# A change to a kernel

A Trainium2 kernel in raw Bass. Each change is traced through the code before it is run; then its result is given, and at the end why.

## The inputs

From the reference program:

~~~python
D_MODEL = 1024
BATCH = 1
SEQ = 512
DEPTH = 2
CHUNK = 64
N_EVEN = (DEPTH + 1) // 2
N_ODD = DEPTH // 2
LRU_WIDTH = 512
LRU_BLOCKS = 8
LRU_BLOCK = LRU_WIDTH // LRU_BLOCKS
LRU_CONV = 4
LRU_C = 8.0
SB_HEADS = 8
SB_HEAD_DIM = 64
SB_WIDTH = SB_HEADS * SB_HEAD_DIM
SB_QBLOCK = 128
EVEN_IN = 2 * LRU_WIDTH + 3 * SB_WIDTH
EVEN_MIX = LRU_WIDTH + SB_WIDTH
SW_HEADS = 16
SW_KV_HEADS = 4
SW_GROUPS = SW_HEADS // SW_KV_HEADS
SW_HEAD_DIM = 64
SW_WINDOW = 128
SW_WINDOW_CHUNKS = SW_WINDOW // CHUNK
ODD_IN = (SW_HEADS + 2 * SW_KV_HEADS) * SW_HEAD_DIM
ROPE_THETA = 10000.0
D_FF = 2816
FFN_CONV = 3
RMS_EPS = 1e-6
kernel_name = "hybrid_rglru_stickbreak_swa_convffn"
~~~

The reference program's inputs, by name, type and shape:

~~~text
x: float32 [1, 512, 1024]
positions: int32 [1, 512]
even_w_in: float32 [1, 1024, 2560]
even_conv_w: float32 [1, 4, 512]
even_conv_b: float32 [1, 512]
lru_w_a: float32 [1, 8, 64, 64]
lru_b_a: float32 [1, 8, 64]
lru_w_x: float32 [1, 8, 64, 64]
lru_b_x: float32 [1, 8, 64]
lru_lambda: float32 [1, 512]
even_w_out: float32 [1, 1024, 1024]
odd_w_qkv: float32 [1, 1024, 1536]
odd_sinks: float32 [1, 16]
odd_w_o: float32 [1, 1024, 1024]
ffn_w_up: float32 [2, 1024, 5632]
ffn_conv_w: float32 [2, 3, 5632]
ffn_conv_b: float32 [2, 5632]
ffn_w_down: float32 [2, 2816, 1024]
norm_mix_pre: float32 [2, 1024]
norm_mix_post: float32 [2, 1024]
norm_ffn_pre: float32 [2, 1024]
norm_ffn_post: float32 [2, 1024]
~~~

## The kernel

This version passes the check below. Parts that the changes do not touch are left out, as marked.

~~~python
from contextlib import ExitStack
import numpy as np
import concourse.bass as bass
from concourse import mybir
F32 = mybir.dt.float32
F32R = mybir.dt.float32r
BF16 = mybir.dt.bfloat16
I32 = mybir.dt.int32
ALU = mybir.AluOpType
ACT = mybir.ActivationFunctionType
AX = mybir.AxisListType
P = 128
T = 512
D = 1024
DT = D // P
TT = T // P
LRU = 512
LT = LRU // P
HD = 64
SB_HEADS = 8
F = 2816
FT = F // P
CHUNK = 64
NCH = T // CHUNK
KV = 4
EPS = 1e-6
SCALE = HD ** -0.5
MASKED = -1e30
RING = 3
UK = 8
DOWN_K = [(0, 8), (8, 16), (16, FT)]
N_IN, N_OUT, N_UP, N_DOWN, N_QKV = 10, 4, FT, 4 * len(DOWN_K), 6
U_IN = 0
U_OUT = [N_IN, 0]
U_UP = [U_OUT[0] + N_OUT, 0]
U_DOWN = [U_UP[0] + N_UP, 0]
U_QKV = U_DOWN[0] + N_DOWN
U_OUT[1] = U_QKV + N_QKV
U_UP[1] = U_OUT[1] + N_OUT
# ... lines 40 to 49 stand in the diff
V_ROWSF = 4 * 2 * FT
def group_of(u):
    shift = 0
    for layer in range(2):
        if u >= U_DOWN[layer] + N_DOWN:
            shift += G_SHIFT
        elif u >= U_DOWN[layer]:
# ... lines 57 to 62 stand in the diff
    for layer in range(2):
        if U_UP[layer] <= u < U_DOWN[layer]:
# ... lines 65 to 68 left out
def build(nc, io, out):
    es = ExitStack()
    def sem(name):
        return es.enter_context(nc.semaphore(name))
    base = (nc.sbuf_base + 31) // 32 * 32
    where = [base]
    def at(name, shape, dt, offset):
        return nc.alloc_sbuf_tensor_at(name, shape, dt, offset=offset)
# ... lines 77 to 93 left out
    hx_hi = place("hx_hi", [P, DT, T], F32R)
    hx_lo = place("hx_lo", [P, DT, T], F32R)
    const = place("const", [P, 4 * P + 2], F32)
    ident, ones, tri, mask = (const[:, P * i:P * i + P] for i in range(4))
# ... lines 98 to 103 left out
    narrow = place("narrow", [P, 10, 8], F32)
    std = place("std", [P, TT], F32)
    rcol = place("rcol", [P, TT], F32)
    sink = place("sink", [P, 8], F32)
    sink_row = place("sink_row", [P, 16], F32)
    rbc = place("rbc", [P, T], F32)
# ... lines 110 to 113 left out
    sumsq = place("sumsq", [P, T], F32)
    tmp0 = where[0]
    ug = place("ug", [P, T], F32)
    uv = place("uv", [P, T], F32)
    cg = place("cg", [P, T], F32)
    cv = place("cv", [P, T], F32)
    big0 = where[0]
# ... lines 121 to 127 stand in the diff
    def inbig(name, shape, dt):
        t = at(name, shape, dt, big.at_)
# ... lines 130 to 133 left out
    OFF = [0, T, 2 * T, T + (T - P)]
    yb_hi = inbig("yb_hi", [P, LT, T], F32R)
    yb_lo = inbig("yb_lo", [P, LT, T], F32R)
# ... lines 137 to 146 left out
    ya_hi = at("ya_hi", [P, LT, T], F32R, big.at_)
    lru_a = at("lru_a", [P, LT, T], F32, big.at_)
    lru_r = inbig("lru_r", [P, LT, T], F32)
    ya_lo = at("ya_lo", [P, LT, T], F32R, big.at_)
# ... lines 151 to 160 left out
    y_hi = inbig("y_hi", [P, DT, T], F32R)
    y_lo = inbig("y_lo", [P, DT, T], F32R)
# ... lines 163 to 165 left out
    kz = [inbig("kz0", [P, KV, T], F32), at("kz1", [P, KV, T], F32, tmp0)]
# ... lines 167 to 169 left out
    rp = [[inbig(f"rp0{b}", [P, T], F32) for b in range(2)]]
# ... lines 171 to 176 left out
    x_tok = at("x_tok", [P, TT, D], F32, m_at + TT * D * 4)
    last_gain = at("last_gain", [P, D], F32, tables_at)
    ps = es.enter_context(nc.psum_tensor("ps", [P, 8 * T], F32))
# ... lines 180 to 185 stand in the diff
        if N_IN <= g < N_IN + N_OUT:
            return OUT0_BANKS[g - N_IN]
        return 2 * (g % 3) if g < N_IN else 2 * ((g - N_IN) % 3)
    def half_bank(n):
        return n if n < 6 else 6 + n % 2
# ... lines 191 to 197 left out
    w_loaded = [sem(f"w_loaded{s}") for s in range(RING)]
    w_hi_done, w_lo_done, unit_done, group_evac = (sem(n) for n in (
        "w_hi_done", "w_lo_done", "unit_done", "group_evac"))
    half_mm, half_evac = sem("half_mm"), sem("half_evac")
    zeroed, consts_cast, vec_mm, vec_done, xt_mm, xt_copied = (sem(n) for n in (
        "zeroed", "consts_cast", "vec_mm", "vec_done", "xt_mm", "xt_copied"))
    hx_hi_done, hx_ready, post_t, x_new, m_first = (sem(n) for n in (
# ... lines 205 to 210 stand in the diff
    y_hi_done, y_ready = sem("y_hi_done"), sem("y_ready")
    ya_hi_done, ya_ready, yb_hi_done, yb_ready = (sem(n) for n in ("ya_hi_done", "ya_ready", "yb_hi_done", "yb_ready"))
    z_mm, abs_done, exp_done, ln_done, sp_done, sp_hi_done, sp_lo_done = (sem(n) for n in (
        "z_mm", "abs_done", "exp_done", "ln_done", "sp_done", "sp_hi_done", "sp_lo_done"))
    cum_mm, w_done, av_mm = (sem(n) for n in ("cum_mm", "w_done", "av_mm"))
    scaled, center, tapped, gelu_done, prod_done, g_hi_done, g_ready = (sem(n) for n in (
        "scaled", "center", "tapped", "gelu_done", "prod_done", "g_hi_done", "g_ready"))
    rope_sw = [[sem(f"rope_swapped{i}{b}") for b in range(2)] for i in range(2)]
    rope_raw, rope_mul, rope_done, v_shift, v_raw = (sem(n) for n in (
        "rope_raw", "rope_mul", "rope_done", "v_shift", "v_raw"))
    k_copied, kz_zeroed = sem("k_copied"), sem("kz_zeroed")
# ... lines 222 to 225 left out
    tok_sum, tok_std, tok_rms, out_done, stored = (sem(n) for n in ("tok_sum", "tok_std", "tok_rms", "out_done", "stored"))
# ... lines 227 to 230 left out
    def gain(which, layer, i):
        c = 16 * which + 8 * layer + i
        return vec[:, c:c + 1]
# ... lines 234 to 257 left out
    def _(sp_):
# ... lines 259 to 263 left out
        def load(u, src, dst=None):
# ... lines 265 to 293 left out
        for src, n in rows:
            sp_.dma_start(vrow[row:row + n, 0, :], src).then_inc(vec_in, 16)
            row += n
        for layer in range(2):
# ... lines 298 to 313 left out
        for layer in range(2):
# ... lines 315 to 354 left out
            with sp_.Fori(0, 4) as i:
                for c, (k0, k1) in enumerate(DOWN_K):
                    u = U_DOWN[layer] + c
                    slot_free(u, i, RING)
                    src = w_down[k0 * P:k1 * P, bass.ds(i * 256, 256)].rearrange("(k p) n -> p k n", p=P)
# ... lines 360 to 365 left out
        sp_.wait_ge(stored, 16 * 2 * TT)
    @block.gpsimd
    def _(pool):
        pool.memset(gate_w[:], 0.0).then_inc(zeroed, 1)
# ... lines 370 to 390 stand in the diff
            s = u % RING
# ... lines 392 to 406 stand in the diff
            act.wait_ge(first_in[n], 16)
            act.activation(w_hi[u][:, ks], w_raw[u][:, ks], ACT.Copy).then_inc(piece_signal(n, first_hi, w_hi_done), 1)
        for i in range(DT):
# ... lines 410 to 412 left out
            act.activation(hx_hi[:, i, :], x[:, i, :], ACT.Identity, scale=gain(0, 0, i)).then_inc(hx_hi_done, 1)
# ... lines 414 to 495 left out
        act.wait_ge(lru_dve, 4 + LT + 1)
# ... lines 497 to 527 stand in the diff
            act.wait_ge(scaled, f + 1)
            if i is not None or j or layer:
                act.wait_ge(prod_done, f)
            act.activation(cg[:], ug[:], ACT.Identity, scale=col(ffn_vec(layer, 2, j)), bias=col(ffn_vec(layer, 3, j))).then_inc(center, 1)
            act.wait_ge(group_evac, evacuated(g) if i is None else i * RING + evacuated(g))
# ... lines 533 to 542 left out
        def token_squares(u, mp, b):
            if b == 0:
                act.wait_ge(mtok_mm, mp + 1)
                if mp:
                    act.wait_ge(mtok_sq, TT * mp)
            else:
                act.wait_ge(unit_done, u + 1)
            for t in (2 * b, 2 * b + 1):
                c0 = T * group_banks(group_of(u)) + 256 * t
                act.activation(sq[b][:, 256 * (t % 2):256 * (t % 2) + 256], ps[:, c0:c0 + 256], ACT.Square, accum_out=narrow[:, t, mp:mp + 1]).then_inc(mtok_sq, 1)
        def ffn(layer):
# ... lines 554 to 560 left out
            for mp in range(4):
                for c in range(3):
                    u = U_DOWN[layer] + 3 * mp + c
                    v = u + 2
# ... lines 565 to 595 stand in the diff
        for k in range(2, N_QKV - 1):
            split_hi(U_QKV + k + 2)
            swap_halves(act, k, 1)
        for c in range(NCH + 2):
# ... lines 600 to 624 left out
            if c >= 2:
                d = c - 2
                act.wait_ge(o_mm, d + 1)
                act.activation(y_hi[:, :, CHUNK * d:CHUNK * d + CHUNK],
# ... lines 629 to 636 stand in the diff
        def split_lo(u, k=UK, i=None):
# ... lines 638 to 654 stand in the diff
        dve.tensor_scalar(tri_r[:], tri, -1.0, None, ALU.mult)
        dve.tensor_scalar(ones_r[:], ones, -1.0, None, ALU.mult)
        dve.tensor_copy(ident_r[:], ident)
        dve.tensor_copy(mask_r[:], mask).then_inc(consts_cast, 1)
        def first_split_lo(n):
            u, ks = first_piece(n)
# ... lines 661 to 836 left out
        dve.wait_ge(lru_dve, 4 + LT)
        dve.tensor_tensor(xc[:], xc[:], gr[:], ALU.mult).then_inc(lru_dve, 1)
        dve.wait_ge(ya_hi_done, 1)
        dve.tensor_tensor(ya_lo[:], xc[:], ya_hi[:], ALU.subtract).then_inc(ya_ready, 1)
        sb_out(SB_HEADS - 1)
        dve.wait_ge(av_mm, SB_HEADS)
# ... lines 843 to 886 stand in the diff
            b0 = group_banks(g)
# ... lines 888 to 895 stand in the diff
                        dve.wait_ge(center, 2 * f + b + 1)
                    else:
                        dve.wait_ge(tapped, 4 * f + b + 1)
                    dve.scalar_tensor_tensor(out=dst[:, s:], in0=src[:, 0:T - s], scalar=col(ffn_vec(layer, 2 - s, j + FT * b)),
                                             in1=dst[:, s:], op0=ALU.mult, op1=ALU.add).then_inc(tapped, 1)
# ... lines 901 to 930 left out
        def ffn(layer):
# ... lines 932 to 938 left out
            for mp in range(4):
                for c in range(3):
                    u = U_DOWN[layer] + 3 * mp + c
                    v = u + 2
# ... lines 943 to 959 stand in the diff
            dve.wait_ge(unit_done, u + 1)
            if i >= 2:
# ... lines 962 to 970 stand in the diff
            for b in range(2):
# ... lines 972 to 1029 left out
        for c in range(NCH):
# ... lines 1031 to 1034 left out
                sw_lo(c - 2)
            if c in (4, 5):
# ... lines 1037 to 1044 stand in the diff
        def three(dst, s_hi, s_lo, r_hi, r_lo, first, last):
            pe.matmul(dst, s_hi, r_hi, start=first, stop=False)
            pe.matmul(dst, s_hi, r_lo, start=False, stop=False)
            return pe.matmul(dst, s_lo, r_hi, start=False, stop=last)
        def unit_ready(u, i=None):
            pe.wait_ge(w_lo_done, u + 1 if i is None else i * RING + (u + 1))
        def banks_free(g, i=None):
            if i is not None:
                pe.wait_ge(group_evac, i * RING + evacuated(g - 3))
            elif g >= 3:
                q = g - 3 - G_QKV
                if 0 <= q < N_QKV - 1:
                    pe.wait_ge(rope_raw, 2 * q + 2)
                elif q == N_QKV - 1:
                    pe.wait_ge(v_raw, TT)
                else:
                    pe.wait_ge(group_evac, evacuated(g - 3))
# ... lines 1062 to 1070 stand in the diff
                    last.then_inc(m_first, 1)
            return last
        def tokens(u, b0, fill=None):
            s = u % RING
            for t in range(TT):
                dst = ps[:, T * b0 + 256 * t:T * b0 + 256 * t + 256]
# ... lines 1077 to 1079 left out
                for k in range(UK):
                    r = [w[s][:, k].rearrange("p b n -> p (b n)") for w in (w_hi, w_lo)]
                    last = three(dst, hx_hi[:, k, tt], hx_lo[:, k, tt], r[0], r[1], k == 0, k == UK - 1)
            return last
# ... lines 1084 to 1133 stand in the diff
        def turn(i):
            pe.wait_ge(x_loaded[i // 2], 16)
# ... lines 1136 to 1152 left out
        def fill_start(k):
# ... lines 1154 to 1157 left out
            if k == DT - 1:
                pe.wait_ge(xt_copied, DT)
                mean_square(0)
        def start_ready(k):
            pe.wait_ge(hx_ready, k + 1)
# ... lines 1163 to 1169 stand in the diff
            u, b = n // 2, n % 2
            dst = bank(half_bank(n))
            if n == 6:
                pe.wait_ge(rbc_done, 1)
            if n == 7:
                pe.wait_ge(std_done, 1)
# ... lines 1176 to 1222 left out
        def lru_gates():
            pe.wait_ge(gates_in, 64)
            pe.wait_ge(half_evac, 12)
            for t in range(LT):
                pe.wait_ge(xc_tap, 3 * (t + 1))
                for b in range(2):
# ... lines 1229 to 1244 stand in the diff
        half(5)
        for h in range(SB_HEADS - 1):
# ... lines 1247 to 1251 left out
            sb_cum(h)
            half(7 + 2 * h)
# ... lines 1254 to 1298 stand in the diff
                    unit(u0 + 2 + j, hx, i=i)
# ... lines 1300 to 1306 stand in the diff
                else:
                    pe.wait_ge(mtok_done, 2)
                for c, (k0, k1) in enumerate(DOWN_K):
                    u = U_DOWN[layer] + 3 * mp + c
                    unit_ready(u)
                    pe.wait_ge(g_ready, FT * layer + k1)
# ... lines 1313 to 1324 left out
                    if mp < 2 and c < 2:
                        for i in range(4 * mp + 2 * c, 4 * mp + 2 * c + 2):
                            if i >= 2:
                                pe.wait_ge(xtok_copied, i - 1)
                            for t in range(TT):
                                last = pe.transpose(bank(6 + i % 2)[:, P * t:P * t + P], x[:, i, P * t:P * t + P], ident)
# ... lines 1331 to 1338 stand in the diff
        def sw_scores(c):
# ... lines 1340 to 1342 left out
            k0 = 0 if c == 0 else CHUNK * (c - 1)
            for e in range(8):
                kv, h = e % KV, e // KV
                dst = ps[:, T * sw_banks(c) + P * e:T * sw_banks(c) + P * e + kw]
# ... lines 1347 to 1357 left out
        def sw_values(c):
            pe.wait_ge(pt_copied, 2 * (c + 1))
            if c >= 2:
                pe.wait_ge(y_ready, c - 1)
            if c == 0:
                pe.wait_ge(v_raw, TT)
            if c == 2:
# ... lines 1365 to 1371 stand in the diff
            last.then_inc(o_mm, 1)
        def first_scores():
            pe.wait_ge(kz_zeroed, 2)
# ... lines 1375 to 1420 left out
~~~

## The check

Each version is built for the chip and then run in the instruction-level simulator with its race detector on. The run must end, and the outputs must be finite and agree with the reference within bounds. A version can fail by a data race, a semaphore race, a deadlock, NaN or inf, wrong values, a read of memory that it has not written, or a refusal by the build. The simulator fills memory that was never written with NaN and refuses most reads of bytes that still belong to an earlier tile.

## Change 1, to the kernel above

~~~diff
--- before.py
+++ after.py
@@ -40,10 +40,8 @@
 U_DOWN[1] = U_UP[1] + N_UP
 N_UNITS = U_DOWN[1] + N_DOWN
 G_SHIFT = N_DOWN - 4
-def n_sums(n):
-    return DT - 1 if n % 2 == 0 else DT - 2
-def sums_before(n):
-    return sum(n_sums(i) for i in range(n))
+HALF = T // 2
+N_BOUNDARY = 3
 V_CONV = 64
 V_CONVB, V_BA, V_BX, V_LAM = V_CONV + 16, V_CONV + 20, V_CONV + 24, V_CONV + 28
 V_ROWS0 = V_LAM + 4
@@ -57,6 +55,17 @@
             return U_DOWN[layer] - shift + (u - U_DOWN[layer]) // len(DOWN_K)
     return u - shift
 G_QKV = group_of(U_QKV)
+HALVED = {U_UP[0], U_UP[0] + 1, U_QKV, U_QKV + 1, U_UP[1], U_UP[1] + 1}
+def post_squares(bi):
+    return 8 * bi
+def post_sums(bi):
+    return (0, 9, 9 + 5)[bi]
+def pre_sums(p):
+    return (DT - 1) * p
+def a_halves(bi):
+    return (0, 3, 4)[bi]
+def full_tiles(bi):
+    return (0, 1, 4)[bi]
 def evacuated(g):
     return g + 1 - N_IN if g < G_QKV else g + 1 - N_IN - N_QKV
 def dmas_of(u):
@@ -121,7 +130,7 @@
     g_hi = place("g_hi", [P, FT, T], F32R)
     g_lo = place("g_lo", [P, FT, T], F32R)
     assert where[0] <= nc.sbuf_usable_end, (where[0], nc.sbuf_usable_end)
-    sq = [at(f"sq{b}", [P, T], F32, tmp0 + 2 * b * T * 4) for b in range(2)]
+    sq = [at(f"sq{b}", [P, T], F32, tmp0 + (0, 2, 3)[b] * T * 4) for b in range(3)]
     diag = at("diag", [P, TT, P], F32, tmp0 + T * 4)
     class big:
         at_ = big0
@@ -180,6 +189,14 @@
     def bank(b, n=1):
         return ps[:, T * b:T * (b + n)]
     OUT0_BANKS = [6, 0, 4, 2]
+    def tokens_of(h):
+        return slice(HALF * h, HALF * h + HALF)
+    def halves(t):
+        return t.rearrange("p (h c) -> p h c", h=2)
+    def out_tile(u, b0, b):
+        if u in HALVED:
+            return bank(b0, 2).rearrange("p (h b c) -> p b h c", h=2, b=2)[:, b]
+        return halves(bank(b0 + b))
     def group_banks(g):
         if g == G_QKV + N_QKV - 1:
             return 6
@@ -205,6 +222,9 @@
         "hx_hi_done", "hx_ready", "post_t", "x_new", "m_first"))
     sq_done, sum_done, ms_mm, std_done, rcol_done, diag_done, bc_mm, rbc_done = (sem(n) for n in (
         "sq_done", "sum_done", "ms_mm", "std_done", "rcol_done", "diag_done", "bc_mm", "rbc_done"))
+    psq_done, psum_done, pms_mm, pstd_done, prcol_done, pdiag_done, pbc_mm = (sem(n) for n in (
+        "psq_done", "psum_done", "pms_mm", "pstd_done", "prcol_done", "pdiag_done", "pbc_mm"))
+    ahalf_mm, ahalf_evac = sem("ahalf_mm"), sem("ahalf_evac")
     setup_v, setup_a = sem("setup_v"), sem("setup_a")
     xc_center, xc_tap, gate_mm, gate_act, lru_act, lru_dve = (sem(n) for n in (
         "xc_center", "xc_tap", "gate_mm", "gate_act", "lru_act", "lru_dve"))
@@ -370,21 +390,48 @@
         for e in range(4):
             pool.wait_ge(zeroed, e + 1)
             pool.memset(kzs[HD * (1 - e % 2):HD * (1 - e % 2) + HD, e, :], 0.0).then_inc(zeroed, 1)
-        for n in range(7):
-            if n == 5:
-                pool.wait_ge(rope_raw, 2)
-                for a in range(2):
-                    pool.memset(kz[a][HD * (1 - a):HD * (1 - a) + HD], 0.0).then_inc(kz_zeroed, 1)
-            for i in range(1, n_sums(n) + 1):
-                pool.wait_ge(sq_done, DT * n + i + 1)
+        def pre_norm(p):
+            for i in range(1, DT):
+                pool.wait_ge(sq_done, DT * p + i + 1)
                 if i == 1:
-                    if n:
-                        pool.wait_ge(ms_mm, n)
+                    if p:
+                        pool.wait_ge(pms_mm, 2 * p)
                     ins = pool.tensor_tensor(sumsq[:], sq[0][:], sq[1][:], ALU.add)
                 else:
-                    pool.wait_ge(sum_done, sums_before(n) + i - 1)
+                    pool.wait_ge(sum_done, pre_sums(p) + i - 1)
                     ins = pool.tensor_tensor(sumsq[:], sumsq[:], sq[i % 2][:], ALU.add)
                 ins.then_inc(sum_done, 1)
+        def whole_sums(bi, n):
+            for i in range(1, n):
+                pool.wait_ge(psq_done, post_squares(bi) + i + 1)
+                if i == 1:
+                    pool.wait_ge(ms_mm, bi + 1)
+                    ins = pool.tensor_tensor(sumsq[:], sq[0][:], sq[1][:], ALU.add)
+                else:
+                    pool.wait_ge(psum_done, post_sums(bi) + i - 1)
+                    ins = pool.tensor_tensor(sumsq[:], sumsq[:], sq[i % 3][:], ALU.add)
+                ins.then_inc(psum_done, 1)
+        def half_sums(bi, h):
+            for j in range(2):
+                q = 2 + 3 * h + j
+                pool.wait_ge(psq_done, post_squares(bi) + q + 1)
+                for b in range(2):
+                    pool.wait_ge(psum_done, post_sums(bi) + 1 + 4 * h + 2 * j + b)
+                    pool.tensor_tensor(sumsq[:, tokens_of(h)], sumsq[:, tokens_of(h)], sq[q % 3][:, tokens_of(b)], ALU.add).then_inc(psum_done, 1)
+        pre_norm(0)
+        whole_sums(0, 2)
+        half_sums(0, 0)
+        half_sums(0, 1)
+        pre_norm(1)
+        whole_sums(1, 6)
+        pre_norm(2)
+        pool.wait_ge(rope_raw, 2)
+        for a in range(2):
+            pool.memset(kz[a][HD * (1 - a):HD * (1 - a) + HD], 0.0).then_inc(kz_zeroed, 1)
+        whole_sums(2, 2)
+        half_sums(2, 0)
+        half_sums(2, 1)
+        pre_norm(3)
     @block.scalar
     def _(act):
         def split_hi(u, k=UK, i=None, per=RING, cnt=0):
@@ -392,15 +439,28 @@
             at_ = loaded_at(u)
             act.wait_ge(w_loaded[s], at_ if i is None else i * cnt + at_)
             act.activation(w_hi[s][:, 0:k], w_raw[s][:, 0:k], ACT.Copy).then_inc(w_hi_done, 1)
-        def square(n, i, src):
+        def square(p, i, src):
             if i >= 2:
-                act.wait_ge(sum_done, sums_before(n) + max(1, i - 2))
-            elif n:
-                act.wait_ge(ms_mm, n)
+                act.wait_ge(sum_done, pre_sums(p) + max(1, i - 2))
+            elif p:
+                act.wait_ge(pms_mm, 2 * p)
             act.activation(sq[i % 2][:], src, ACT.Square).then_inc(sq_done, 1)
-        def root(n):
-            act.wait_ge(ms_mm, n + 1)
+        def root(p):
+            act.wait_ge(ms_mm, p + 1)
             act.activation(std[:], bank(7)[:, 0:TT], ACT.Sqrt, scale=1.0 / D, bias=eps).then_inc(std_done, 1)
+        def post_square(bi, q, src):
+            if q < 3:
+                act.wait_ge(ms_mm, bi + 1)
+            elif bi == 1:
+                act.wait_ge(psum_done, post_sums(bi) + max(1, q - 3))
+            elif q == 7:
+                act.wait_ge(pms_mm, 2 * bi + 1)
+            else:
+                act.wait_ge(psum_done, post_sums(bi) + {3: 1, 4: 1, 5: 3, 6: 5}[q])
+            act.activation(sq[q % 3][:], src, ACT.Square).then_inc(psq_done, 1)
+        def post_root(bi, h):
+            act.wait_ge(pms_mm, 2 * bi + h + 1)
+            act.activation(std[:, 2 * h:2 * h + 2], bank(7)[:, 2 * h:2 * h + 2], ACT.Sqrt, scale=1.0 / D, bias=eps).then_inc(pstd_done, 1)
         eps = narrow[:, 9, 0:1]
         def first_split_hi(n):
             u, ks = first_piece(n)
@@ -497,31 +557,49 @@
         act.activation(ya_hi[:], xc[:], ACT.Copy).then_inc(ya_hi_done, 1)
         sb_out(SB_HEADS - 1)
         sines()
-        def boundary(bi, n, which, layer, u):
-            root(n)
-            for i in range(DT):
-                act.wait_ge(x_new, DT * bi + i + 1)
-                act.activation(hx_hi[:, i, :], x[:, i, :], ACT.Identity, scale=gain(which, layer, i)).then_inc(hx_hi_done, 1)
-                square(n + 1, i, x[:, i, :])
-            split_hi(u + 2)
-            root(n + 1)
-        def out_projection(layer, n):
-            for j in range(N_OUT):
-                u = U_OUT[layer] + j
-                if j == N_OUT - 1:
-                    act.preload_act_table_set("sqrt_and_others")
-                m_squares(n, u, j, 0)
-                if j == N_OUT - 1:
-                    split_hi(u + 2)
-                m_squares(n, u, j, 1)
-                if 0 < j < N_OUT - 1:
-                    split_hi(u + 2)
-        def m_squares(n, u, mp, b):
-            if b == 0:
-                act.wait_ge(m_first, 4 * (n // 2) + mp + 1)
+        def whole_squares(bi, i, u):
+            for b in range(2):
+                if b == 0:
+                    act.wait_ge(m_first, full_tiles(bi) + i + 1)
+                else:
+                    act.wait_ge(unit_done, u + 1)
+                post_square(bi, 2 * i + b, bank(group_banks(group_of(u)) + b))
+        def half_square(bi, h, j, u):
+            if h == 0:
+                act.wait_ge(ahalf_mm, a_halves(bi) + j + 1)
             else:
                 act.wait_ge(unit_done, u + 1)
-            square(n, 2 * mp + b, bank(group_banks(group_of(u)) + b))
+            post_square(bi, 6 + h if bi == 1 else 2 + 3 * h + j, bank(group_banks(group_of(u)) + h))
+        def boundary(bi, which, layer, last, u):
+            def hi(h, i):
+                act.wait_ge(x_new, 2 * DT * bi + DT * h + i + 1)
+                act.activation(hx_hi[:, i, tokens_of(h)], x[:, i, tokens_of(h)], ACT.Identity,
+                               scale=gain(which, layer, i)).then_inc(hx_hi_done, 1)
+            act.preload_act_table_set("sqrt_and_others")
+            for j, v in enumerate(last):
+                half_square(bi, 0, j, v)
+            post_root(bi, 0)
+            if len(last) > 1:
+                half_square(bi, 1, 0, last[0])
+            for i in range(DT):
+                hi(0, i)
+                if i == 2:
+                    split_hi(u)
+                if i == 4 and len(last) > 1:
+                    half_square(bi, 1, 1, last[1])
+            half_square(bi, 1, len(last) - 1, last[-1])
+            split_hi(u + 1)
+            post_root(bi, 1)
+            for i in range(DT):
+                hi(1, i)
+                square(bi + 1, i, x[:, i, :])
+                if i == 4:
+                    split_hi(u + 2)
+            root(bi + 1)
+        def out_projection(layer):
+            u = U_OUT[layer]
+            whole_squares(2 * layer, 0, u)
+            split_hi(u + 3)
         def ffn_up(layer, j, u, i=None):
             f = FT * layer + j
             g = group_of(u)
@@ -565,31 +643,28 @@
                     if v < U_DOWN[layer] + N_DOWN:
                         k0, k1 = DOWN_K[(3 * mp + c + 2) % 3]
                         split_hi(v, k1 - k0)
-                    elif v < N_UNITS and c < 2:
-                        split_hi(v)
+                    if layer == 0:
+                        if c == 2 and mp < 3:
+                            whole_squares(1, mp, u)
+                        continue
                     if c == 2 and mp == 3:
                         act.preload_act_table_set("sqrt_and_others")
                     if c == 2:
                         for b in range(2):
-                            if b and mp == 3 and v < N_UNITS:
-                                split_hi(v)
-                            if layer == 0:
-                                m_squares(3, u, mp, b)
-                            else:
-                                token_squares(u, mp, b)
-                                if mp == 3:
-                                    act.wait_ge(tok_sum, b + 1)
-                                    act.activation(std[:, 2 * b:2 * b + 2], narrow[:, 2 * b:2 * b + 2, 4], ACT.Sqrt,
-                                                   scale=1.0 / D, bias=eps).then_inc(tok_std, 1)
-                    if layer == 1 and mp < 2 and c < 2:
+                            token_squares(u, mp, b)
+                            if mp == 3:
+                                act.wait_ge(tok_sum, b + 1)
+                                act.activation(std[:, 2 * b:2 * b + 2], narrow[:, 2 * b:2 * b + 2, 4], ACT.Sqrt,
+                                               scale=1.0 / D, bias=eps).then_inc(tok_std, 1)
+                    if mp < 2 and c < 2:
                         for i in range(4 * mp + 2 * c, 4 * mp + 2 * c + 2):
                             act.wait_ge(xtok_mm, i + 1)
                             act.activation(x_tok[:, :, P * i:P * i + P], bank(6 + i % 2).rearrange("p (t c) -> p t c", c=P),
                                            ACT.Copy).then_inc(xtok_copied, 1)
-        out_projection(0, 1)
-        boundary(0, 1, 2, 0, U_UP[0])
+        out_projection(0)
+        boundary(0, 2, 0, [U_OUT[0] + j for j in (1, 2, 3)], U_UP[0])
         ffn(0)
-        boundary(1, 3, 0, 1, U_QKV)
+        boundary(1, 0, 1, [U_QKV - 1], U_QKV)
         swap_halves(act, 0, 1)
         split_hi(U_QKV + 3)
         swap_halves(act, 1, 1)
@@ -629,8 +704,8 @@
                                bank(6 + d % 2).rearrange("p (k t) -> p k t", t=CHUNK), ACT.Copy).then_inc(y_hi_done, 1)
             if c in (3, 4):
                 split_hi(U_OUT[1] + c - 2)
-        out_projection(1, 5)
-        boundary(2, 5, 2, 1, U_UP[1])
+        out_projection(1)
+        boundary(2, 2, 1, [U_OUT[1] + j for j in (1, 2, 3)], U_UP[1])
         ffn(1)
     @block.vector
     def _(dve):
@@ -638,17 +713,24 @@
             s = u % RING
             dve.wait_ge(w_hi_done, u + 1 if i is None else i * RING + (u + 1))
             dve.tensor_tensor(w_lo[s][:, 0:k], w_raw[s][:, 0:k], w_hi[s][:, 0:k], ALU.subtract).then_inc(w_lo_done, 1)
-        def inverse_rms(n):
-            dve.wait_ge(std_done, n + 1)
-            if n:
-                dve.wait_ge(diag_done, n)
+        def inverse_rms(p):
+            dve.wait_ge(std_done, p + 1)
+            if p:
+                dve.wait_ge(pdiag_done, 2 * p)
             dve.reciprocal(rcol[:], std[:]).then_inc(rcol_done, 1)
-            dve.wait_ge(rcol_done, n + 1)
+            dve.wait_ge(rcol_done, p + 1)
             for t in range(TT):
                 ins = dve.tensor_scalar(diag[:, t, :], ident, rcol[:, t:t + 1], None, ALU.mult)
             ins.then_inc(diag_done, 1)
-        def spread(n):
-            dve.wait_ge(bc_mm, n + 1)
+        def post_inverse(bi, h):
+            dve.wait_ge(pstd_done, 2 * bi + h + 1)
+            dve.reciprocal(rcol[:, 2 * h:2 * h + 2], std[:, 2 * h:2 * h + 2]).then_inc(prcol_done, 1)
+            dve.wait_ge(prcol_done, 2 * bi + h + 1)
+            for t in (2 * h, 2 * h + 1):
+                ins = dve.tensor_scalar(diag[:, t, :], ident, rcol[:, t:t + 1], None, ALU.mult)
+            ins.then_inc(pdiag_done, 1)
+        def spread(p):
+            dve.wait_ge(bc_mm, p + 1)
             dve.tensor_copy(rbc[:], bank(6)).then_inc(rbc_done, 1)
         dve.memset(narrow[:, 9, 0:1], EPS)
         dve.wait_ge(const_in, 16)
@@ -843,44 +925,60 @@
         dve.wait_ge(cum_mm, SB_HEADS)
         rotary_angles()
         rotary_signs()
-        def m_copy(n, u, mp, pair, between=None):
+        def m_copy(bi, i, u):
             for b in range(2):
-                if b and between is not None:
-                    split_lo(between)
-                dve.wait_ge(sq_done, DT * n + 2 * mp + b + 1)
-                ins = dve.tensor_copy(m[:, 2 * mp + b, :], bank(pair + b))
+                dve.wait_ge(psq_done, post_squares(bi) + 2 * i + b + 1)
+                ins = dve.tensor_copy(m[:, 2 * i + b, :], bank(group_banks(group_of(u)) + b))
             ins.then_inc(group_evac, 1)
-        def out_projection(layer, n):
-            for j in range(N_OUT):
-                u = U_OUT[layer] + j
-                m_copy(n, u, j, group_banks(group_of(u)), between=u + 2 if j == N_OUT - 1 else None)
-                if 0 < j < N_OUT - 1:
-                    split_lo(u + 2)
-        def boundary(bi, n, post, pre, u):
-            inverse_rms(n)
-            dve.wait_ge(bc_mm, n + 1)
-            def normed(i):
-                dve.scalar_tensor_tensor(out=m[:, i, :], in0=m[:, i, :], scalar=gain(*post, i), in1=bank(6),
+        def half_copy(bi, h, j, u):
+            q, i = (6 + h, 3) if bi == 1 else (2 + 3 * h + j, 1 + j)
+            dve.wait_ge(psq_done, post_squares(bi) + q + 1)
+            ins = dve.tensor_copy(m[:, 2 * i:2 * i + 2, tokens_of(h)], halves(bank(group_banks(group_of(u)) + h)))
+            ins.then_inc(group_evac if h else ahalf_evac, 1)
+        def out_projection(layer):
+            u = U_OUT[layer]
+            m_copy(2 * layer, 0, u)
+            split_lo(u + 3)
+        def boundary(bi, post, pre, last, u):
+            def normed(h, i):
+                mi = m[:, i, tokens_of(h)]
+                dve.scalar_tensor_tensor(out=mi, in0=mi, scalar=gain(*post, i), in1=bank(6 + h)[:, 0:HALF],
                                          op0=ALU.mult, op1=ALU.mult).then_inc(post_t, 1)
-            def add(i):
-                dve.wait_ge(post_t, DT * bi + i + 1)
-                dve.tensor_tensor(x[:, i, :], x[:, i, :], m[:, i, :], ALU.add).then_inc(x_new, 1)
-            def lo(i):
-                dve.wait_ge(hx_hi_done, DT * (bi + 1) + i + 1)
-                dve.scalar_tensor_tensor(out=hx_lo[:, i, :], in0=x[:, i, :], scalar=gain(*pre, i), in1=hx_hi[:, i, :],
-                                         op0=ALU.mult, op1=ALU.subtract).then_inc(hx_ready, 1)
-            normed(0)
-            add(0)
-            for i in range(DT):
-                if i + 1 < DT:
-                    normed(i + 1)
-                lo(i)
-                if i + 1 < DT:
-                    add(i + 1)
-            split_lo(u + 2)
-            inverse_rms(n + 1)
-            spread(n + 1)
-            dve.wait_ge(rbc_done, (n + 1) // 2 + 1)
+            def add(h, i):
+                dve.wait_ge(post_t, 2 * DT * bi + DT * h + i + 1)
+                dve.tensor_tensor(x[:, i, tokens_of(h)], x[:, i, tokens_of(h)], m[:, i, tokens_of(h)], ALU.add).then_inc(x_new, 1)
+            def lo(h, i):
+                dve.wait_ge(hx_hi_done, DT + 2 * DT * bi + DT * h + i + 1)
+                dve.scalar_tensor_tensor(out=hx_lo[:, i, tokens_of(h)], in0=x[:, i, tokens_of(h)], scalar=gain(*pre, i),
+                                         in1=hx_hi[:, i, tokens_of(h)], op0=ALU.mult, op1=ALU.subtract).then_inc(hx_ready, 1)
+            for j, v in enumerate(last):
+                half_copy(bi, 0, j, v)
+            post_inverse(bi, 0)
+            if len(last) > 1:
+                half_copy(bi, 1, 0, last[0])
+            for h in range(2):
+                dve.wait_ge(pbc_mm, 2 * bi + h + 1)
+                normed(h, 0)
+                add(h, 0)
+                for i in range(DT):
+                    if i + 1 < DT:
+                        normed(h, i + 1)
+                    lo(h, i)
+                    if i + 1 < DT:
+                        add(h, i + 1)
+                    if h == 0 and i == 3 and len(last) > 1:
+                        half_copy(bi, 1, 1, last[1])
+                    if h == 0 and i == 4:
+                        split_lo(u)
+                    if h == 1 and i == 5:
+                        split_lo(u + 2)
+                if h == 0:
+                    half_copy(bi, 1, len(last) - 1, last[-1])
+                    post_inverse(bi, 1)
+                    split_lo(u + 1)
+            inverse_rms(bi + 1)
+            spread(bi + 1)
+            dve.wait_ge(rbc_done, bi + 2)
         def ffn_up(layer, j, u, i=None):
             f = FT * layer + j
             g = group_of(u)
@@ -888,8 +986,8 @@
             dve.wait_ge(unit_done, u + 1 if i is None else i * RING + (u + 1))
             if i is not None or j or layer:
                 dve.wait_ge(tapped, 4 * f)
-            dve.tensor_tensor(ug[:], bank(b0), rbc[:], ALU.mult).then_inc(scaled, 1)
-            dve.tensor_tensor(uv[:], bank(b0 + 1), rbc[:], ALU.mult).then_inc(group_evac, 1)
+            dve.tensor_tensor(halves(ug[:]), out_tile(u, b0, 0), halves(rbc[:]), ALU.mult).then_inc(scaled, 1)
+            dve.tensor_tensor(halves(uv[:]), out_tile(u, b0, 1), halves(rbc[:]), ALU.mult).then_inc(group_evac, 1)
             for s in (1, 2):
                 for b, (src, dst) in enumerate(((ug, cg), (uv, cv))):
                     if s == 1:
@@ -943,17 +1041,15 @@
                     if v < U_DOWN[layer] + N_DOWN:
                         k0, k1 = DOWN_K[(3 * mp + c + 2) % 3]
                         split_lo(v, k1 - k0)
-                    elif v < N_UNITS and c < 2:
-                        split_lo(v)
-                    if c == 2 and layer == 0:
-                        m_copy(3, u, mp, group_banks(group_of(u)), between=v if mp == 3 else None)
+                    if c == 2 and layer == 0 and mp < 3:
+                        m_copy(1, mp, u)
                     if c == 2 and layer == 1:
                         for b in range(2):
                             token_gains(u, mp, b)
-        out_projection(0, 1)
-        boundary(0, 1, (1, 0), (2, 0), U_UP[0])
+        out_projection(0)
+        boundary(0, (1, 0), (2, 0), [U_OUT[0] + j for j in (1, 2, 3)], U_UP[0])
         ffn(0)
-        boundary(1, 3, (3, 0), (0, 1), U_QKV)
+        boundary(1, (3, 0), (0, 1), [U_QKV - 1], U_QKV)
         def raw(i):
             u = U_QKV + i
             b0 = group_banks(group_of(u))
@@ -962,9 +1058,10 @@
                 dve.wait_ge(rope_done, 2 * i)
             for b in range(2):
                 if i == 0:
-                    ins = dve.tensor_tensor(rp[0][b][:], bank(b0 + b), rbc[:], ALU.mult)
+                    ins = dve.tensor_tensor(halves(rp[0][b][:]), out_tile(u, b0, b), halves(rbc[:]), ALU.mult)
                 else:
-                    ins = dve.scalar_tensor_tensor(out=rp[i % 2][b][:], in0=bank(b0 + b), scalar=SCALE, in1=rbc[:], op0=ALU.mult, op1=ALU.mult)
+                    ins = dve.scalar_tensor_tensor(out=halves(rp[i % 2][b][:]), in0=out_tile(u, b0, b), scalar=SCALE,
+                                                   in1=halves(rbc[:]), op0=ALU.mult, op1=ALU.mult)
                 ins.then_inc(rope_raw, 1)
         def rope_finish(i):
             r, sw = rp[i % 2], rsw[i % 2]
@@ -1037,8 +1134,8 @@
                 split_lo(U_OUT[1] + c - 3)
         sw_lo(NCH - 2)
         sw_lo(NCH - 1)
-        out_projection(1, 5)
-        boundary(2, 5, (1, 1), (2, 1), U_UP[1])
+        out_projection(1)
+        boundary(2, (1, 1), (2, 1), [U_OUT[1] + j for j in (1, 2, 3)], U_UP[1])
         ffn(1)
     @block.tensor
     def _(pe):
@@ -1062,9 +1159,11 @@
         def weights(u, k, b):
             s = u % RING
             return w_hi[s][:, k, b, :], w_lo[s][:, k, b, :]
-        def columns(u, ks, src, b0, k_first=0, k_last=UK - 1, koff=0, signal_first=False):
+        def columns(u, ks, src, b0, k_first=0, k_last=UK - 1, koff=0, signal_first=False, hooks=None):
             for b in range(2):
                 for k in ks:
+                    if hooks and (b, k) in hooks:
+                        hooks[b, k]()
                     last = three(bank(b0 + b), *weights(u, k, b), src[0][:, k + koff, :], src[1][:, k + koff, :],
                                  k + koff == k_first, k + koff == k_last)
                 if signal_first and b == 0:
@@ -1084,50 +1183,55 @@
         hx = (hx_hi, hx_lo)
         y = (y_hi, y_lo)
         gg = (g_hi, g_lo)
-        def mean_square(n):
-            if n:
-                pe.wait_ge(std_done, n)
-            srcs = [(sumsq, sum_done, sums_before(n + 1))]
-            if n_sums(n) < DT - 1:
-                srcs.append((sq[1], sq_done, DT * (n + 1)))
-            for i, (src, ready, value) in enumerate(srcs):
-                pe.wait_ge(ready, value)
-                for t in range(TT):
-                    last = pe.matmul(bank(7)[:, t:t + 1], src[:, P * t:P * t + P], ones[:, 0:1], start=i == 0 and t == 0,
-                                     stop=i == len(srcs) - 1 and t == TT - 1)
+        def mean_square(p):
+            if p:
+                pe.wait_ge(pstd_done, 2 * p)
+            pe.wait_ge(sum_done, pre_sums(p + 1))
+            for t in range(TT):
+                last = pe.matmul(bank(7)[:, t:t + 1], sumsq[:, P * t:P * t + P], ones[:, 0:1], start=t == 0, stop=t == TT - 1)
             last.then_inc(ms_mm, 1)
+        def post_mean_square(bi, h):
+            if h:
+                pe.wait_ge(pstd_done, 2 * bi + 1)
+            else:
+                pe.wait_ge(std_done, bi + 1)
+            pe.wait_ge(psum_done, post_sums(bi) + (5 if bi == 1 else 5 + 4 * h))
+            q = 6 + h if bi == 1 else 4 + 3 * h
+            pe.wait_ge(psq_done, post_squares(bi) + q + 1)
+            for t in (2 * h, 2 * h + 1):
+                c = P * (t - 2 * h)
+                srcs = (sumsq[:, P * t:P * t + P], sq[q % 3][:, c:c + P], sq[q % 3][:, HALF + c:HALF + c + P])
+                for i, src in enumerate(srcs):
+                    last = pe.matmul(bank(7)[:, t:t + 1], src, ones[:, 0:1], start=i == 0 and t == 2 * h, stop=i == 2 and t == 2 * h + 1)
+            last.then_inc(pms_mm, 1)
+        def post_spread(bi, h):
+            pe.wait_ge(pdiag_done, 2 * bi + h + 1)
+            if h:
+                pe.wait_ge(pstd_done, 2 * bi + 2)
+            pe.matmul(bank(6 + h)[:, 0:HALF], ones, diag[:, 2 * h:2 * h + 2, :].rearrange("p t c -> p (t c)"),
+                      start=True, stop=True).then_inc(pbc_mm, 1)
         def keep_clock(n, b):
             for _ in range(n):
                 pe.matmul(bank(b), ident_r[:], const_r[:], start=True, stop=True)
         def spread(n):
             pe.wait_ge(diag_done, n + 1)
             pe.matmul(bank(6), ones, diag[:].rearrange("p t c -> p (t c)"), start=True, stop=True).then_inc(bc_mm, 1)
-        def first_two(u, ready, fill=None, k_from=0):
-            for j in range(2):
-                banks_free(group_of(u + j))
-                if u:
-                    unit_ready(u + j)
-            for k in range(k_from, UK):
+        def first_two(ready, fill):
+            for k in range(UK):
                 ready(k)
-                if fill is not None:
-                    fill(k)
-                for j in range(2):
-                    b0 = group_banks(group_of(u + j))
-                    src = y if u in U_OUT else hx
-                    last = None
+                fill(k)
+                for u in range(2):
                     for b in range(2):
-                        last = three(bank(b0 + b), *weights(u + j, k, b), src[0][:, k, :], src[1][:, k, :], k == 0, k == UK - 1)
-                        if u in U_OUT and k == UK - 1 and b == 0:
-                            last.then_inc(m_first, 1)
-                        if u == U_IN and k == UK - 1 and b == 0:
+                        last = three(bank(half_bank(2 * u + b)), *weights(u, k, b), hx_hi[:, k, :], hx_lo[:, k, :], k == 0, k == UK - 1)
+                        if u == 0 and k == UK - 1 and b == 0:
                             last.then_inc(half_mm, 1)
                     if k == UK - 1:
                         last.then_inc(unit_done, 1)
-        def unit(u, src, i=None):
+        def unit(u, src, i=None, hooks=None):
             g = group_of(u)
             banks_free(g, i)
             unit_ready(u, i)
-            columns(u, range(UK), src, group_banks(g), signal_first=src is y).then_inc(unit_done, 1)
+            columns(u, range(UK), src, group_banks(g), signal_first=src is y, hooks=hooks).then_inc(unit_done, 1)
         pe.wait_ge(const_in, 16)
         pe.wait_ge(pregain_in, 16)
         pe.transpose(bank(5)[:, 0:16], vrow[0:16, 0, :], ident[0:16, 0:16]).then_inc(vec_mm, 1)
@@ -1163,7 +1267,7 @@
             if k % 2 == 0:
                 piece_wait(pe, k, first_lo, w_lo_done)
                 piece_wait(pe, k + 1, first_lo, w_lo_done)
-        first_two(U_IN, start_ready, fill=fill_start)
+        first_two(start_ready, fill_start)
         spread(0)
         pe.wait_ge(vec_done, 2)
         def half(n):
@@ -1229,16 +1333,39 @@
                     if t:
                         pe.wait_ge(gate_act, 2 * t - 1 + b)
                     pe.matmul(bank(6 + b), gate_w[:, b, t, :], xc[:, t, :], start=True, stop=True).then_inc(gate_mm, 1)
-        def out_part(j, ks, first=False, end=False):
-            u = U_OUT[0] + j
+        def mixer_out(layer, k):
+            if layer == 1:
+                return y_hi[:, k, :], y_lo[:, k, :]
+            return (ya_hi[:, k, :], ya_lo[:, k, :]) if k < LT else (yb_hi[:, k - LT, :], yb_lo[:, k - LT, :])
+        def out_whole(layer, ks, first=False, end=False):
+            u = U_OUT[layer]
             for k in ks:
-                src = [(t[0][:, k, :] if k < LT else t[1][:, k - LT, :]) for t in ((ya_hi, yb_hi), (ya_lo, yb_lo))]
                 for b in range(2):
-                    last = three(bank(group_banks(N_IN + j) + b), *weights(u, k, b), *src, first and k == ks[0], end and k == ks[-1])
+                    last = three(bank(group_banks(group_of(u)) + b), *weights(u, k, b), *mixer_out(layer, k),
+                                 first and k == ks[0], end and k == ks[-1])
                     if end and k == ks[-1] and b == 0:
                         last.then_inc(m_first, 1)
             if end:
                 last.then_inc(unit_done, 1)
+        def out_half(layer, j, h, k, first, last):
+            u = U_OUT[layer] + j
+            hi, lo = mixer_out(layer, k)
+            for b in range(2):
+                dst = bank(group_banks(group_of(u)) + h)[:, tokens_of(b)]
+                ins = three(dst, *weights(u, k, b), hi[:, tokens_of(h)], lo[:, tokens_of(h)], first and b == 0, last and b == 1)
+            return ins
+        def down_half(u, h, k, k0):
+            for b in range(2):
+                dst = bank(group_banks(group_of(u)) + h)[:, tokens_of(b)]
+                ins = three(dst, *weights(u, k - k0, b), g_hi[:, k, tokens_of(h)], g_lo[:, k, tokens_of(h)],
+                            k == 0 and b == 0, k == FT - 1 and b == 1)
+            return ins
+        def first_half(u, h, k):
+            for b in range(2):
+                dst = bank(group_banks(group_of(u)) + h)[:, tokens_of(b)]
+                ins = three(dst, *weights(u, k, b), hx_hi[:, k, tokens_of(h)], hx_lo[:, k, tokens_of(h)], k == 0 and b == 0,
+                            k == UK - 1 and b == 1)
+            return ins
         pe.wait_ge(consts_cast, 1)
         half(4)
         sb_z(0)
@@ -1254,45 +1381,92 @@
             if h == 3:
                 sb_z(h + 1)
             sb_av(h)
-        ready = [4, 5, 6]
+        ready, rest = [4, 5, 6], [0, 1, 2, 3, 7]
         unit_ready(U_OUT[0])
         pe.wait_ge(half_evac, 2 * N_IN)
         pe.wait_ge(yb_ready, 6)
-        out_part(0, ready, first=True)
+        out_whole(0, ready, first=True)
         sb_cum(SB_HEADS - 1)
         unit_ready(U_OUT[0] + 1)
         pe.wait_ge(yb_ready, 7)
-        out_part(1, ready, first=True)
+        for h in range(2):
+            for k in ready:
+                out_half(0, 1, h, k, k == ready[0], False)
         sb_av(SB_HEADS - 1)
-        unit_ready(U_OUT[0] + 2)
-        out_part(2, ready, first=True)
         pe.wait_ge(ya_ready, 1)
-        out_part(0, [0, 1, 2, 3])
+        out_whole(0, [0, 1, 2, 3])
         pe.wait_ge(yb_ready, 8)
-        out_part(0, [7], end=True)
-        for j in (1, 2):
-            out_part(j, [0, 1, 2, 3, 7], end=True)
-        unit_ready(U_OUT[0] + 3)
-        out_part(3, range(UK), first=True, end=True)
-        def boundary(n, bi, u):
-            mean_square(n)
-            keep_clock(7, 6)
-            spread(n)
-            keep_clock(13, 7)
-            first_two(u, lambda k: pe.wait_ge(hx_ready, DT * (bi + 1) + k + 1),
-                      fill=lambda k: mean_square(n + 1) if k == DT - 1 else None)
-            spread(n + 1)
+        out_whole(0, [7], end=True)
+        def out_halves(layer):
+            bi = 2 * layer
+            ks = {1: rest if layer == 0 else range(UK), 2: range(UK), 3: range(UK)}
+            for h in range(2):
+                step = 0
+                for j in (1, 2, 3):
+                    u = U_OUT[layer] + j
+                    if h == 0:
+                        unit_ready(u)
+                        if layer == 1:
+                            banks_free(group_of(u))
+                    for k in ks[j]:
+                        if h and step == 3:
+                            if layer == 0:
+                                pe.wait_ge(group_evac, 1)
+                            post_mean_square(bi, 0)
+                        if h and step == 7:
+                            post_spread(bi, 0)
+                        step += 1
+                        last = out_half(layer, j, h, k, k == 0 and (layer, j) != (0, 1), k == UK - 1)
+                    last.then_inc(unit_done if h else ahalf_mm, 1)
+        def down_halves():
+            for h in range(2):
+                for c, (k0, k1) in enumerate(DOWN_K):
+                    u = U_DOWN[0] + 9 + c
+                    if h == 0:
+                        unit_ready(u)
+                        if c == 0:
+                            banks_free(group_of(u))
+                    for k in range(k0, k1):
+                        if h and k == 3:
+                            post_mean_square(1, 0)
+                        if h and k == 7:
+                            post_spread(1, 0)
+                        last = down_half(u, h, k, k0)
+                    if h:
+                        last.then_inc(unit_done, 1)
+                if h == 0:
+                    last.then_inc(ahalf_mm, 1)
+        def first_units(bi, u):
+            a_copied, evac = a_halves(bi) + (1 if bi == 1 else 3), evacuated(group_of(u) - 1)
+            pe.wait_ge(ahalf_evac, a_copied)
+            for j in range(2):
+                unit_ready(u + j)
+                for k in range(UK):
+                    if j == 0 and k == 3:
+                        post_mean_square(bi, 1)
+                    if j == 1 and k == 1:
+                        post_spread(bi, 1)
+                    pe.wait_ge(hx_ready, DT + 2 * DT * bi + k + 1)
+                    first_half(u + j, 0, k)
+            pe.wait_ge(group_evac, evac)
+            for k in range(UK):
+                pe.wait_ge(hx_ready, 2 * DT + 2 * DT * bi + k + 1)
+                for j in range(2):
+                    last = first_half(u + j, 1, k)
+                    if k == UK - 1:
+                        last.then_inc(unit_done, 1)
+            unit(u + 2, hx, hooks={(0, 6): lambda: mean_square(bi + 1), (1, 1): lambda: spread(bi + 1)})
         def out_projection(layer):
-            if layer == 0:
-                return
-            first_two(U_OUT[1], lambda k: pe.wait_ge(y_ready, NCH))
-            for j in range(2, N_OUT):
-                unit(U_OUT[layer] + j, y)
+            if layer == 1:
+                pe.wait_ge(y_ready, NCH)
+                banks_free(group_of(U_OUT[1]))
+                unit_ready(U_OUT[1])
+                out_whole(1, range(UK), first=True, end=True)
+            out_halves(layer)
         def ffn(layer, bi):
             u0 = U_UP[layer]
-            n = 4 * layer + 1
-            boundary(n, bi, u0)
-            for j in range(2, 5):
+            first_units(bi, u0)
+            for j in range(3, 5):
                 unit(u0 + j, hx)
             with pe.Fori(1, 6) as i:
                 for j in range(RING):
@@ -1300,7 +1474,7 @@
             for j in range(20, FT):
                 unit(u0 + j, hx)
             g_up = group_of(U_DOWN[layer])
-            for mp in range(4):
+            for mp in range(3 + layer):
                 b0 = group_banks(g_up + mp)
                 if layer == 0 or mp < 3:
                     banks_free(g_up + mp)
@@ -1331,8 +1505,9 @@
                             last.then_inc(xtok_mm, 1)
         out_projection(0)
         ffn(0, 0)
-        boundary(3, 1, U_QKV)
-        for k in range(2, N_QKV):
+        down_halves()
+        first_units(1, U_QKV)
+        for k in range(3, N_QKV):
             u = U_QKV + k
             if k < N_QKV - 1:
                 unit(u, hx)
@@ -1365,7 +1540,7 @@
                 pe.wait_ge(v_shift, 32)
             kw = HD if c == 0 else P
             v = v1[0:HD, 0] if c == 0 else (v1[:, (c - 1) // 2] if c % 2 else v1s[:, c // 2])
-            for e in range(8):
+            for e in (0, 4, 1, 5, 2, 6, 3, 7):
                 kv, h = e % KV, e // KV
                 dst = bank(6 + c % 2)[HD * h:HD * h + HD, P * kv:P * kv + P]
                 last = pe.matmul(dst, v[:, HD * kv:HD * kv + HD], probT[c % 2][0:kw, e, :], start=True, stop=True)
~~~

### Trace

1. Hunks in order.
- Constants: `HALVED` and counter bases replace `n_sums`.
- Setup: a third `sq` tile at `tmp0 + 3*T*4`; `out_tile`, `halves`, `tokens_of`; new p* and ahalf semaphores.
- Pool: sums split into pre and post norms; the `kz` memset moves after `pre_norm(2)`.
- ACT and DVE: boundary in two token halves; weight splits moved; `ffn_up` and `raw` read through `out_tile`.
- PE: `out_halves`, `down_halves`, `first_units`; bank 6 or 7 holds each half's spread; the old `boundary`'s `keep_clock` calls gone.
- `sw_values` order becomes 0,4,1,5,...

2. Numbers. U_OUT[0]=10, U_UP[0]=14, U_DOWN[0]=36, U_QKV=48, U_OUT[1]=54, U_UP[1]=58. Groups: G_QKV=40, U_OUT[1] 46, U_UP[1] 50. Bank pairs: units 10-13 take 6,0,4,2; groups 14,15,16 take 2,4,0; groups 37-42 take 0,2,4,0,2,4; groups 46-52 take 0,2,4,0,2,4,0.

3. Does packing two output blocks in one bank break accumulation? `three(dst, ..., first and b == 0, last and b == 1)` sets start only on columns 0:256. As the Trainium skill says in PSUM, that clears the bank's bits on the written quadrants, so b=1's first write overwrites and later ones add. In layer 0, j=1 starts at k=4 and `(layer, j) != (0, 1)` stops a restart at k=0. This is right.

4. Does the reader match? `first_half` puts half h in bank b0+h, block b at 256b. `"p (h b c) -> p b h c"` then `[:, b]` gives (h, c), matching `halves(ug[:])`. The PE Fori passes u0+2+j, never u0 or u0+1. The DVE loop's own argument is left out, but its waits have the same i*RING form.

5. `first_units` has no `banks_free`. bi=0: units 14 and 15 write banks 2 and 4, which are the h=0 banks of units 13 and 12; `ahalf_evac` 0+3 covers them. Banks 3 and 5 follow `group_evac` = evacuated(13) = 4. bi=1: banks 0 and 2 held groups 37 and 38, whose `m_copy` calls precede the half copy on the in-order DVE queue, and the wait is `ahalf_evac` 4. Banks 1 and 3 wait for 30. bi=2: banks 2 and 4 are the h=0 banks of groups 47 and 48, wait 7; then 34. Group 49 reuses bank 0 and `banks_free` waits for 31, which `m_copy` of group 46 supplies. All counts are met exactly.

6. Square ring, bi=0 and bi=2 (q%3). q3 overwrites q0 after psum 1; q4 overwrites q1 after 1; q5 overwrites q2 after 3 (two half adds); q6 overwrites q3 after 5; q7 overwrites q4 after `pms_mm` 2bi+1, since PE reads q4. bi=1: q5 waits 2, q6 waits 3, q7 waits 4, each the add that read the predecessor. Totals per boundary: 1+4+4=9, then 5, then 9, giving bases 0, 9, 14. `half_sums` waits step 1..8 before each add. `post_mean_square` waits 5 and 9 (5 for bi=1), plus psq for q=4, 7 or 6, 7. Each half gets every tile once.

7. Norm banks. bi=0 writes bank 7 after `group_evac` 1, so unit 10 is copied out. h=1 writes after `pstd_done` 2bi+1. `post_spread(bi,1)` overwrites bank 7 after `pstd_done` 2bi+2. Could `mean_square(bi+1)` hit bank 7 while `normed(1, i)` reads it? Its `sum_done` needs square 7, which needs x_new of the last add, which waits post_t of normed(1,7). Ordered. `spread(bi+1)` on bank 6 comes later still. In `post_mean_square`, t=2h+1 starts with clear bits, so it overwrites.

8. std, rcol, diag. The halves are disjoint. `inverse_rms(bi+1)` rewrites diag after DVE has waited for `pbc_mm` 2bi+2. The m tiles that `half_copy` writes are read by `normed` after `pbc_mm`, which descends from a later DVE instruction's `pdiag_done`.

9. Weight slots. Unit 13 shares slot 1 with unit 10; `whole_squares` waits for `unit_done` 11 before `split_hi(13)`. Unit 14 (slot 2, unit 11) follows `half_square(1,0)` waiting for 12; 15 and 16 follow 14. At bi=1, `split_hi(48)` overwrites slot 0 of unit 45 after hi(0,2), and the spread feeding it is issued at k=7, before unit 45's last matmuls. Is PE still reading? ACT waits only for `w_loaded`, so safety needs the load to wait for unit_done of u-3. `slot_free` is left out. The older code split at c=1 with the same sole wait, which is consistent with such a rule, but the line cannot be checked.
Split order: 48, 49, 50 in boundary, then `split_hi(U_QKV + 3)`; none is missed or doubled.

10. Deadlock at bi=0. PE at step 3 waits for squares 0-4, which ACT issues before `post_root(0)`. PE at step 7 waits for pdiag from DVE, which has finished the three h=0 copies. DVE at i=3 waits for q6; ACT issues it after hi(0,4), needing five adds, and add(0,4) is already issued. Unit 15's weights come after `post_inverse(bi,1)`, whose pms comes from unit 14's k=3 hook, before `unit_ready(u+1)`. The last hook (1,1) waits for diag_done, and DVE has already issued `split_lo(u+2)`. No cycle.
bi=1: `split_hi(48)` would wait for unit 45, which needs only the spread already fed. It clears.

11. m_first: 1, then three down tiles, giving 4, then 5 for `whole_squares(2,...)`; the layer 0 signalling line in the down loop is not printed. psq is 8 per boundary, hx_ready 8+16bi. `ms_mm`, `std_done`, `rbc_done` advance once per pre-norm.

12. Aliases. sq[2] lies on `cv`. At bi=1 the first squares follow `g_ready` 22, after cv's readers. The `kz` memset follows `rope_raw` 2, after PE's use of diag. At bi=2, `y_ready` NCH precedes. At bi=0, whatever lines 137-160 put at `tmp0 + 3*T*4` is unseen.

13. `sw_values`: every matmul has start=True and stands alone, with h in separate quadrants; clearing bits harms nothing, and the increment stays on e=7.

14. Weighing. No fault appears in the printed counts. The riskiest access is `split_hi(48)` over unit 45's weights, resting on the load's unseen wait; next is sq[2] at bi=0. The riskiest printed access, banks 0 and 2 in `first_units`, is closed by `pe.wait_ge(ahalf_evac, a_copied)`. The forecast is a pass.

Verdict before the run: it passes the check (chance of passing: 76 in 100).

### Result

The version deadlocked.

~~~text
DeadlockException: Deadlock detected!
simulate(): machine quiescent with 19 timeline(s) still parked — deadlock:
  core 0 I-180: parked on SemWait { wait: SyncWait { sync_type: semaphore, id: 125, ant_name: Some("unit_done"), wait_mode: sem_ge_imm, wait_value: Some(5), wait_reg: None }, receive_overhead_ns: 0 }
  core 0 I-2037: parked on SemWait { wait: SyncWait { sync_type: semaphore, id: 127, ant_name: Some("half_mm"), wait_mode: sem_ge_imm, wait_value: Some(4), wait_reg: None }, receive_overhead_ns: 7 }
  core 0 I-3969: parked on SemWait { wait: SyncWait { sync_type: semaphore, id: 179, ant_name: Some("w_done"), wait_mode: sem_ge_imm, wait_value: Some(1), wait_reg: None }, receive_overhead_ns: 12 }
  core 0 I-502: parked on SemWait { wait: SyncWait { sync_type: semaphore, id: 148, ant_name: Some("psq_done"), wait_mode: sem_ge_imm, wait_value: Some(2), wait_reg: None }, receive_overhead_ns: 8 }
[cut]
~~~

## Trying a fix

The printed part of the message, which is cut, shows waits for `half_mm` 4, `unit_done` 5, `w_done` 1 and `psq_done` 2. `psq_done` 2 is Pool's first wait in `whole_sums(0, 2)`; the stall lies earlier, in the input projection. Before the change, `first_two` tested `u == U_IN`, its argument, so both `j` passes signalled `half_mm`: two increments. The rewrite makes `u` the loop variable and tests `u == 0`, so unit 1's first half signals nothing. If later even halves signal once each, as is likely, halves 0, 4 and 6 give only 3 where half 6's reader wants 4. That reader stops, and `w_done` likely follows. The repair restores unit 1's increment at its producing matmul. The other rewritten signals keep their totals.

~~~diff
--- before.py
+++ after.py
@@ -1224,5 +1224,5 @@
                     for b in range(2):
                         last = three(bank(half_bank(2 * u + b)), *weights(u, k, b), hx_hi[:, k, :], hx_lo[:, k, :], k == 0, k == UK - 1)
-                        if u == 0 and k == UK - 1 and b == 0:
+                        if k == UK - 1 and b == 0:
                             last.then_inc(half_mm, 1)
                     if k == UK - 1:
~~~

Units 0 and 1 again give two `half_mm` increments, each on the last matmul of the first half, so half 6 can supply count 4. No memory or new wait is added. The remaining risk is a second fault behind this early stall: the half boundaries have not run, and the third `sq` tile and the early weight splits rest partly on left-out lines. Their printed counts balance, so a pass is more likely than not. Chance of passing: 77 in 100.

The patched version passed the check.

The run confirms that the missing increment was the fault and that no second one stops the check; the patched version was not run on a chip. The patch cures it and gives up nothing of the change. That half 6's reader wants 4 is a guess at left-out lines. "The other rewritten signals keep their totals" is false: `m_first` now ends at 5 instead of 12, and `x_new` rises 16 times per boundary instead of 8, with waits rewritten to match.

## Why change 1 failed

The rule is semaphore arithmetic from the code: a wait for at least a count is met only if the increments that can happen without that wait having passed reach the count. A chip would hang as well: the Trainium skill's page on debugging hangs lists unsatisfiable semaphore waits as a cause.

The trace in hindsight. No step visited `first_two(ready, fill)`. Step 1 does not list its rewrite, and step 11, the counter audit, covers `m_first`, `psq_done`, `hx_ready`, `ms_mm`, `std_done` and `rbc_done` but not `half_mm`. Step 10 looked for cycles only at the boundaries, starting at bi=0, so the opening input projection was taken as unchanged.

Step 14's "No fault appears in the printed counts" is therefore false: the diff prints both the removed and the added condition. Nothing in the change reduces what waits on `half_mm`, and the surrounding `half(4)`, `half(5)` calls stay.

The open worry of step 9, `split_hi(48)` over unit 45's weights, is no fault shown by any run: the patched version has the same code and passed.

To carry over. When a helper is specialised and a loop index takes over the name of a former argument, re-evaluate every condition on that name for each iteration and compare the number of semaphore increments before and after.
